# A change to a kernel

A Trainium2 kernel in Tile. Each change is traced through the code before it is run; then its result is given, and at the end why.

## The inputs

From the reference program:

~~~python
D_MODEL = 1024
BATCH = 1
SEQ = 256
DEPTH = 1
CHUNK = 64
N_META = 16
QBLK = 128
SB_HEADS = 8
SB_HEAD_DIM = D_MODEL // SB_HEADS
DF_HEADS = 8
DF_HEAD_DIM = D_MODEL // (2 * DF_HEADS)
SB_W = SB_HEADS * SB_HEAD_DIM
DF_QK_W = DF_HEADS * 2 * DF_HEAD_DIM
DF_V_W = DF_HEADS * 2 * DF_HEAD_DIM
IN_W = 3 * SB_W + 2 * DF_QK_W + DF_V_W
D_FF = -(-(8 * D_MODEL) // (3 * 256)) * 256
EPS = 1e-6
RET_HEADS = 4
RET_DK = 128
RET_DV = 256
RET_CHUNK = 128
ROPE_BASE = 10000.0
ATT_PATTERNS = ((128, 1), (512, 4), (2048, 16))
ATT_GROUPS = 3
ATT_HEADS_PER_GROUP = 4
ATT_HEADS = ATT_GROUPS * ATT_HEADS_PER_GROUP
ATT_DH = 128
ATT_QBLOCK = 128
REL_BUCKETS = 32
REL_MAX_EXACT = REL_BUCKETS // 2
REL_MAX_DIST = 2048
N_EXPERTS = 32
TOP_K = 4
D_EXPERT = D_MODEL
SWIGLU_LIMIT = 7.0
SWIGLU_ALPHA = 1.702
MOE_BLOCK = 128
GN_EPS = 1e-5
RET_QK_W = RET_HEADS * RET_DK
RET_V_W = RET_HEADS * RET_DV
ATT_W = ATT_HEADS * ATT_DH
ATT_OUT_W = ATT_HEADS_PER_GROUP * ATT_DH
IN_W_2 = 9728
def setup_inputs(seed=0):
    out = dict(first_inputs(seed))
    for name, value in second_inputs(seed + 1).items():
        if name != "x":
            out[name + "_2"] = value
    return out
def setup_inputs(seed=0):
    import zlib
    import numpy as np
    out = dict(_drawn_inputs(seed))
    spreads = {}
    factors = {'lam_q1': 3.159,
     'lam_k2': 6.636,
     'g_mix_2': 4.868,
     'rel_bias_2': 4.562,
     'g_ffn_2': 3.333,
     'b_router_2': 10.583,
     'b_mlp1_2': 8.0,
     'b_mlp2_2': 63.818,
     'g_final_2': 8.156}
    for name, (base, spread) in spreads.items():
        noise = np.random.default_rng([zlib.crc32(name.encode()), seed]).standard_normal(out[name].shape)
        drawn = base * np.exp(spread * noise) if base else spread * noise
        out[name] = __import__('jax').numpy.asarray(drawn.astype(out[name].dtype))
    for name, factor in factors.items():
        out[name] = (out[name] * factor).astype(out[name].dtype)
    return out
~~~

## The kernel

This version passes the check below. Parts that the changes do not touch are left out, as marked.

~~~python
import math
from contextlib import ExitStack
import ml_dtypes
import numpy as np
import concourse.bass as bass
import concourse.tile as tile
from concourse import mybir
from concourse._compat import with_exitstack
F32 = mybir.dt.float32
F32R = mybir.dt.float32r
BF16 = mybir.dt.bfloat16
I32 = mybir.dt.int32
U32 = mybir.dt.uint32
AF = mybir.ActivationFunctionType
ALU = mybir.AluOpType
AX = mybir.AxisListType
PSUM = bass.MemoryType.PSUM
P = 128
D = 1024
S = 256
NM = 16
L = NM + S
KT = D // P
EPS = 1e-6
NEG = -3.0e38
W = 2048
DENSE = [
# ... lines 28 to 31 left out
LAG = dict(el=3, bp=17, r1=40, wo=2, rg=12, ada=14, head=3, ffn=2, n2=2, n2b=4, sb0=3, sb1=6, df0=1, df1=3, df2=3, df3=4, df4=1, rt0=2, rt1=9, dl0=1, dl1=2, dl2=5, dl3=1)
LAG["in"] = 6
@with_exitstack
def tile_two_blocks(ctx, tc, A, out, dbg=None):
    nc = tc.nc
    mm = nc.tensor.matmul
    tr = nc.tensor.transpose
# ... lines 39 to 43 left out
    RING, SPL = 2, 3
    cst = ctx.enter_context(tc.tile_pool(name="cst", bufs=1))
    big = ctx.enter_context(tc.tile_pool(name="big", bufs=1))
    stage = ctx.enter_context(ExitStack())
    ring = stage.enter_context(tc.tile_pool(name="ring", bufs=RING))
    spl = stage.enter_context(tc.tile_pool(name="spl", bufs=SPL))
    tmp = stage.enter_context(tc.tile_pool(name="tmp", bufs=2))
    acc = stage.enter_context(tc.tile_pool(name="acc", bufs=4, space=PSUM))
    att = stage.enter_context(tc.tile_pool(name="att", bufs=4, space=PSUM))
    heads = ExitStack()
    hd = heads.enter_context(tc.tile_pool(name="hd", bufs=2, side="right"))
    def load(pool, name, shape, dt=F32, tag=None, q=None, src=None):
        t = pool.tile(list(shape), dt, tag=tag or "c_" + name, name="c_" + name)
        (q or nc.scalar).dma_start(t, A[name] if src is None else src)
        return t
    def bigt(name, n=S, dt=F32, k=KT, wide=False):
        if n > S or wide:
            return big.tile([P, k, n], dt, tag="c", name=name, bufs=3)
        return big.tile([P, k, n], dt, tag="b", name=name, bufs=8)
    def pair(name, n=S, wide=False):
        return bigt(name + "h", n, F32R, wide=wide), bigt(name + "l", n, F32R, wide=wide)
    def flat(name):
        return big.tile([P, 2048], F32, tag="b", name=name, bufs=8)
# ... lines 67 to 78 left out
    ones, tri, ident = (cst.tile([P, P], F32, tag="c_" + n, name=n) for n in ("ones", "tri", "ident"))
    c2 = cst.tile([P, KT], F32, name="c2")
    sub = cst.tile([P, 1], F32, name="sub")
    lamv = tmp.tile([P, 256], F32, tag="xg", name="lamv")
    sbm, sbn, dm = masks[:, 0, :], masks[:, 1, :], masks[:, 2, :]
    eps = cst.tile([P, 1], F32, name="eps")
    nc.vector.memset(eps, EPS)
    gneps = cst.tile([P, 1], F32, name="gneps")
    nc.vector.memset(gneps, 1e-5)
    tail = cst.tile([P, KT, P], F32R, tag="tail", name="tail")
    nc.vector.memset(tail.bitcast(F32), 0.0)
    warm = att.tile([P, 512], F32, tag="at", name="warm")
    for _ in range(3):
        mm(warm, eps.to_broadcast([P, P]), eps.to_broadcast([P, 512]), start=True, stop=True)
    def hilo(hi, lo, src, eng=None):
        act(hi, src, AF.Copy)
        (eng or nc.vector).tensor_sub(lo, src, hi.bitcast(F32))
    def hilo_gain(hi, lo, src, gain):
        act(hi, src, AF.Copy, scale=gain)
        stt(lo, src, gain, hi.bitcast(F32), op0=ALU.mult, op1=ALU.subtract)
    def rsqrt(out, src, tmp_, scale, bias, biasv):
        v, t = tmp_
        ts(v, src, scale, biasv, op0=ALU.mult, op1=ALU.add)
        act(out, src, AF.Ln, bias=bias, scale=scale)
        act(out, out, AF.Exp, scale=-0.5)
        nc.vector.tensor_mul(t, out, out)
        stt(t, t, -0.5, v, op0=ALU.mult, op1=ALU.mult)
        stt(out, t, 1.5, out, op0=ALU.add, op1=ALU.mult)
    plan, state = [], {"load": 0, "half": 0, "tick": 0}
    tiles, parts, sides = {}, {}, []
    def feed_loads(upto):
        while state["load"] <= min(upto, len(wops) - 1):
            i = state["load"]
            o = wops[i]
            t = ring.tile([P, W], F32, tag="w", name="w")
            n = o["nk"] * 256
            cut = range(0, n + 1, n // 4 if i < 2 else n)
            for z in range(len(cut) - 1):
                nc.sync.dma_start(t[:, cut[z]:cut[z + 1]], A[o["name"]][o["g"], o["c"], :, cut[z]:cut[z + 1]])
                if i == 0:
                    for k in ((2,), (4, 6), (), ())[z]:
                        nc.sync.dma_start(xr[:, k:k + 2, :], xsrc[:, k:k + 2, :])
            for c, name in ((ones, "ones"),) if i == 0 else ((tri, "tri"), (masks, "masks")) if i == 1 else \
                    ((c2, "c2"), (lamv, "lamv"), (sub, "sub"), (ident, "ident")) if i == 2 else ():
                nc.sync.dma_start(c, A[name])
            tiles[i] = t
            state["load"] += 1
    def feed_halves(upto, between=None):
        while state["half"] <= min(upto, len(hops) - 1):
# ... lines 128 to 131 left out
            hi = spl.tile([P, W // 2], F32R, tag="hi", name="hi")
            lo = spl.tile([P, W // 2], F32R, tag="lo", name="lo")
            for r in (slice(0, 512), slice(512, 1024)) if j < 4 else (slice(0, n),):
                hilo(hi[:, r], lo[:, r], tiles[i][:, k0 * 256 + r.start:k0 * 256 + r.stop])
                if between:
                    between()
            parts[j] = [z.rearrange("p (k c) -> p k c", c=256) for z in (hi, lo)]
            state["half"] += 1
            if k0 + nk == wops[i]["nk"]:
                del tiles[i]
                feed_loads(i + RING)
    def finish(g):
        for _ in g:
            pass
    def tick():
        state["tick"] += 1
        for s in list(sides):
            if s[0] <= state["tick"]:
                try:
                    s[0] = state["tick"] + next(s[1])
                except StopIteration:
                    sides.remove(s)
                break
    def side(gen, lag=1):
        sides.append([state["tick"] + lag, gen])
    def drain(*gens):
        while any(s[1] in gens for s in sides) if gens else sides:
            tick()
    def run_w(o):
# ... lines 161 to 163 left out
        if wide:
            ps = [acc.tile([P, 512], F32, tag="acc", name="ps")[:, :n] for _ in range(2)]
        else:
            bank = acc.tile([P, 2, 256], F32, tag="acc", name="ps")
# ... lines 168 to 182 left out
    def run_t(o):
# ... lines 184 to 186 left out
        banks = [acc.tile([P, 2, 256], F32, tag="acc", name="ps") for _ in range(-(-nb // 2))]
# ... lines 188 to 204 left out
    def w(name, g, mov, evac, n=S, c0=0, nk=8, c=0):
        plan.append(dict(run=run_w, name=name, g=g, c=c, nk=nk, mov=mov, evac=evac, n=n, c0=c0))
    def t_(name, g, mov, evac, starts):
        plan.append(dict(run=run_t, name=name, g=g, c=0, nk=8, mov=mov, evac=evac, starts=starts))
    def do(f):
        plan.append(f)
    cs = cst.tile([P, KT], F32, name="cs")
    def silu_c():
        act(cs, c2, AF.Exp, scale=-1.0)
        nc.vector.tensor_scalar_add(cs, cs, 1.0)
        nc.vector.reciprocal(cs, cs)
        nc.vector.tensor_mul(cs, cs, c2)
    mod = cst.tile([P, 48], F32, name="mod")
    def ada(g0, g1, every):
        late, more = [], bias_parts()
        for g in range(g0, g1):
# ... lines 221 to 225 left out
            s1 = tmp.tile([P, 256], F32, tag="ada", name="ada", bufs=3)
            for k0 in (0, 4):
                t = tmp.tile([P, 4, 256], F32, tag="wa", name="wa", bufs=1)
# ... lines 229 to 243 left out
    def ada_sum(g, s1):
        ps = att.tile([P, 512], F32, tag="at", name="aps")
        for m in range(2):
            mm(ps[:, m:m + 1], s1[:, m * P:(m + 1) * P], ones[:, 0:1], start=True, stop=True)
        nc.vector.tensor_add(mod[:, 2 * g:2 * g + 2], ps[:, 0:2], vec[:, V_BADA + 2 * g:V_BADA + 2 * g + 2])
    lam_init = 0.8 - 0.6 * math.exp(-0.3 * 0)
    nlam = cst.tile([P, 1], F32, name="nlam")
    gsub = cst.tile([P, 1], F32, name="gsub")
    def lam():
        lv = lamv.rearrange("p (a b c) -> p a b c", a=2, b=2)
        lp = tmp.tile([P, 2, 64], F32, tag="si", name="lp", bufs=4)
        nc.vector.tensor_mul(lp, lv[:, :, 0, :], lv[:, :, 1, :])
        ls = tmp.tile([P, 2], F32, tag="ls", name="ls")
        nc.vector.reduce_sum(ls, lp, axis=AX.X)
        act(ls, ls, AF.Exp)
        nc.vector.tensor_sub(nlam, ls[:, 1:2], ls[:, 0:1])
        nc.vector.tensor_scalar_add(nlam, nlam, -lam_init)
        nc.vector.tensor_scalar_mul(gsub, sub, 1.0 - lam_init)
    def sumsq(tag):
        return {"acc": None, "to": tag}
    def add_sq(q, sq, gain=None):
        first = q["acc"] is None
        if first:
# ... lines 267 to 273 left out
            nc.vector.tensor_copy(q["acc"], sq)
        if not first:
            (nc.vector if gain is None else nc.gpsimd).tensor_add(q["acc"], q["acc"], sq)
    def tot_sq(q, ps):
        for m in range(2):
            mm(ps, ones, q["acc"][:, m * 256:(m + 1) * 256], start=m == 0, stop=m == 1)
    def small(n, name):
        return [tmp.tile([P, n], F32, tag="sq", name=name) for _ in range(2)]
    st = {}
    def norm_in():
        h, l = pair("xn", L)
        st["xn"] = (h, l)
        a = tmp.tile([P, 2, L], F32, tag="wa", name="sqa", bufs=1)
# ... lines 287 to 297 left out
        def two():
            for k in (next(ks), next(ks)):
                hilo_gain(h[:, k, :], l[:, k, :], xr[:, k, :], vec[:, V_MIX + k:V_MIX + k + 1])
# ... lines 301 to 309 left out
    def in_factor(a):
        ss = att.tile([P, 512], F32, tag="at", name="ss")
# ... lines 312 to 327 left out
    def qkv(base, hp, scale, head):
        d = {}
        def q(ps):
            def f():
                d["q"] = hd.tile([P, 2, S], F32, tag="q", name="q", bufs=3)
                stt(d["q"], ps, scale, st["rs"], op0=ALU.mult, op1=ALU.mult)
            if "rs" in st:
                f()
            else:
                st["late"] = f
        def k(ps):
            d["k"] = hd.tile([P, 2, L], F32, tag="k", name="k", bufs=3)
            for m in range(2):
                nc.vector.tensor_mul(d["k"][:, m, :], ps[m], st["rsin"][:, :L])
        def v(banks):
            d["v"] = hd.tile([P, 3, 256], F32, tag="v", name="v", bufs=3)
            for i in range(3):
                act(d["v"][:, i, :], banks[i // 2][:, i % 2, :], AF.Copy, scale=st["rsin"][:, L + i:L + i + 1])
            a, b = (96, P) if head is sb_head else (0, NM)
            stt(d["v"][a:b, 2, :], banks[1][32:32 + b - a, 0, :], st["rsin"][a:b, L + 2:L + 3], d["v"][a:b, 2, :], op0=ALU.mult, op1=ALU.add)
            for j in range(2):
                side(head(2 * hp + j, d["q"][:, j, :], d["k"][:, j, :], d["v"][:, :, j * P:(j + 1) * P]), 1 + LAG["head"] * j)
# ... lines 350 to 352 left out
    def sb_head(h, q, k, v):
        z = att.tile([P, 512], F32, tag="at", name="z")
# ... lines 355 to 357 left out
        e = hd.tile([P, 416], F32, tag="p", name="e")
# ... lines 359 to 361 left out
        zs = hd.tile([P, 416], F32, tag="zs", name="zs")
        nc.vector.tensor_add(zs, z[:, :416], sbn)
        u = hd.tile([P, 416], F32, tag="u", name="u")
# ... lines 365 to 367 left out
        c = att.tile([P, 512], F32, tag="at", name="c")
# ... lines 369 to 377 left out
        o = att.tile([P, 512], F32, tag="at", name="o")
# ... lines 379 to 382 left out
    def df_head(h, q, k, v):
        slope = 2.0 ** (-(h + 1))
        p = hd.tile([P, 2, 416], F32, tag="p", name="p")
        sv = [att.tile([P, 512], F32, tag="at", name="s") for _ in range(2)]
# ... lines 387 to 394 left out
        mx = tmp.tile([P, 2, 2], F32, tag="mx", name="mx")
        l = tmp.tile([P, 2, 2], F32, tag="l", name="l")
# ... lines 397 to 408 left out
        t1 = att.tile([P, 512], F32, tag="at", name="t1")
        t2 = att.tile([16, 512], F32, tag="at", name="t2")
# ... lines 411 to 416 left out
        u1 = hd.tile([P, 384], F32, tag="zs", name="u1")
        u2 = hd.tile([16, 256], F32, tag="u", name="u2")
# ... lines 419 to 421 left out
        o = att.tile([P, 512], F32, tag="at", name="o")
# ... lines 423 to 426 left out
        sq = tmp.tile([P, S], F32, tag="sq", name="sq")
# ... lines 428 to 430 left out
        rs = tmp.tile([P, S], F32, tag="xg", name="rsd")
        act(rs, o[:, 256:512], AF.Ln, bias=eps, scale=1.0 / P)
        act(rs, rs, AF.Exp, scale=-0.5)
        on = tmp.tile([P, S], F32, tag="sq", name="on")
# ... lines 435 to 440 left out
    def branch(name, mov, key, nk=8):
        def first(c):
            def f(ps):
                if c == 0:
                    st[key] = bigt(key)
                (nc.scalar.copy if c % 2 else nc.vector.tensor_copy)(st[key][:, 2 * c:2 * c + 2, :], ps)
            return f
        for c in range(4):
            w(name, c, mov, first(c), nk=nk)
    def gate_op(c, i, key, mov, name, g0, factor, c0):
        def f(ps):
            t = tmp.tile([P, 2, S], F32, tag="si", name="gt", bufs=4)
            if factor:
                nc.vector.tensor_mul(t, ps, st["rs"])
            else:
                nc.scalar.copy(t, ps)
            st[key, c, i] = t
        w(name, g0 + 4 * i + c, mov, f, c0=c0)
# ... lines 459 to 476 left out
    def drain_names(f):
        while any(s[1].__name__ == f.__name__ for s in sides):
            tick()
    def close_heads(f):
        drain_names(f)
        heads.close()
# ... lines 483 to 488 left out
    def split_x(key, r, g0, gains):
        for m in range(2):
            j = r.start + m
            hilo_gain(st[key][0][:, j, :S], st[key][1][:, j, :S], x[:, j, :], gains[:, g0 + j:g0 + j + 1])
    def wout(c):
        def f(ps):
            if c == 0:
                st["hn"] = pair("hn", wide=True)
                st["q1"] = sumsq(sqa)
            r = slice(2 * c, 2 * c + 2)
            nc.vector.tensor_add(x[:, r, :], ps, x[:, r, :])
            split_x("hn", r, V_FFN, vec)
            sq = tmp.tile([P, 512], F32, tag="sq", name="sq")
            act(sq, x[:, r, :], AF.Square)
            add_sq(st["q1"], sq)
            if c == 3:
                side(ffn_norm(), LAG["ffn"])
        w("w_out", c, lambda: st["m1"], f)
    def ffn_norm():
        ss = att.tile([P, 512], F32, tag="at", name="ss")
        tot_sq(st["q1"], ss[:, :S])
        rs = rs0
        rsqrt(rs, ss[:, :S], small(S, "rs"), 1.0 / D, eps, EPS)
        st["rs"] = rs.unsqueeze(1).to_broadcast([P, 2, S])
        yield 1
# ... lines 514 to 517 left out
    def ffn(c3, c, n):
        def gt(ps):
            if c == 4 * c3:
                st["act", c3] = pair("ac")
            t = tmp.tile([P, 2, S], F32, tag="si", name="si", bufs=4)
            nc.vector.tensor_mul(t, ps, st["rs"])
            act(t, t, AF.Silu)
            st["si"] = t
        def up(ps):
            u = tmp.tile([P, 2, S], F32, tag="xg", name="up")
            nc.vector.tensor_mul(u, ps, st["rs"])
            nc.vector.tensor_mul(u, u, st["si"])
            j = (2 * c) % 8
            h, l = st["act", c3]
            hilo(h[:, j:j + 2, :], l[:, j:j + 2, :], u)
        w("w_ffn_gate", c, lambda: st["hn"], gt)
        w("w_ffn_up", c, lambda: st["hn"], up)
    def down(c3, c, n):
        def f(ps):
            r = slice(2 * c, 2 * c + 2)
            nc.vector.tensor_add(x[:, r, :], ps, x[:, r, :])
            if c3 == 2:
                if c == 0:
                    st["q2"], st["q3"] = sumsq(sqa), sumsq(sqb)
                    st["g3"] = cst.tile([P, KT], F32, name="gfin2")
                    nc.vector.tensor_mul(st["g3"], vec[:, V_FIN:V_FIN + 8], vec[:, V_FIN:V_FIN + 8])
                    gg = cst.tile([P, KT], F32, name="gg2")
# ... lines 545 to 548 left out
                    sh = tmp.tile([P, KT, 2], F32, tag="sh", name="sh", bufs=1)
# ... lines 550 to 553 left out
                sq = tmp.tile([P, 512], F32, tag="sq", name="sq")
# ... lines 555 to 573 left out
    def norm2(sq):
        nc.scalar.preload_act_table_set("natural_log_exp_and_others")
        ss = att.tile([P, 2, 256], F32, tag="at", name="ss")
# ... lines 577 to 611 left out
    def h2():
        while "h2ok" not in st:
            tick()
        return st["h2"]
    def rg_silu():
        for k in range(KT):
            g = st["rg"][:, k, :]
            act(g, g, AF.Silu, bias=st["shw"][:, k:k + 1])
            if k % 4 == 3 and k < 7:
                yield 1
        nc.scalar.preload_act_table_set("natural_log_exp_and_others")
        yield 1
    def open_heads():
        nonlocal hd
        hd = heads.enter_context(tc.tile_pool(name="hd2", bufs=2, side="right"))
        side(relpos())
    do(open_heads)
    for c in range(4):
        def rgs(ps, c=c):
            if c == 0:
                st["rg"] = bigt("rg")
            while "r2" not in st:
                tick()
            if c == 0:
                st["shw"] = tmp.tile([P, KT], F32, tag="shw", name="shw", bufs=1)
            for m in range(2):
                nc.vector.tensor_copy(st["shw"][:, 2 * c + m:2 * c + m + 1], ps[m][:, S:S + 1])
                nc.vector.tensor_mul(st["rg"][:, 2 * c + m, :], ps[m][:, :S], st["r2"][:, 0, :])
            if c == 3:
                side(rg_silu(), LAG["rg"])
        w("w_in_2", 8 + c, lambda: st["xg"], rgs, n=S + 2)
    rep = nc.dram_tensor("rel_rows", (12, P, 384), F32)
    scr = nc.dram_tensor("rel_scratch", (12, 384), F32)
    def relpos():
        relb = tmp.tile([32, 12], F32, tag="ls", name="relb")
        nc.scalar.dma_start(relb, A["relb"])
        hot = hd.tile([32, 384], F32, tag="p", name="hot")
        nc.scalar.dma_start(hot, A["hot"])
        rmask = hd.tile([12, 384], F32, tag="p", name="rmask")
        nc.scalar.dma_start(rmask, A["rmask"])
        yield 6
        rp = att.tile([P, 512], F32, tag="at", name="rp")
        mm(rp[:12, :384], relb, hot, start=True, stop=True)
        rv_ = hd.tile([12, 384], F32, tag="zs", name="rv_")
# ... lines 656 to 659 left out
    def dil_head(j, jj, q, k, v):
        p = hd.tile([P, 3, 384], F32, tag="p", name="p")
        s0 = att.tile([P, 512], F32, tag="at", name="s0")
        s1 = att.tile([P, 512], F32, tag="at", name="s1")
        s2 = att.tile([P, 512], F32, tag="at", name="s2")
# ... lines 665 to 673 left out
        mx = tmp.tile([P, 2], F32, tag="mx", name="mx")
        l = tmp.tile([P, 2], F32, tag="l", name="l")
# ... lines 676 to 686 left out
        o = att.tile([P, 512], F32, tag="at", name="o")
        for g in range(3):
            t = att.tile([P, 512], F32, tag="at", name="t")
            for i in range(3):
                tr(t[:, i * P:(i + 1) * P], p[:, g, i * P:(i + 1) * P], ident)
            u = hd.tile([P, 384], F32, tag="zs", name="u")
# ... lines 693 to 697 left out
    def dil_pair(jp):
        q, k, v = [], [], []
        def to(lst, tag, scale=None, last=False):
            def f(ps):
                n = L if tag == "k" else S
                y = hd.tile([P, 2, S] if tag != "v" else [P, 2, 256], F32, tag=tag, name=tag, bufs=3)
# ... lines 704 to 714 left out
        def bias():
            if jp == 0:
                at = bigt("at", S, F32R)
                st["at"] = at[:, 0:4, :], at[:, 4:8, :]
            for j in (2 * jp, 2 * jp + 1):
                b = hd.tile([P, 3, S], F32, tag="bias", name="bj")
                nc.gpsimd.dma_start(b, bass.AP(tensor=rep.ap().tensor, offset=127 + P * 384 * j, ap=[[383, P], [P * 384 * 4, 3], [1, S]]))
                st["bias", j] = b
# ... lines 723 to 730 left out
    def rot(d, key):
        def f(ps):
            if "rope" not in st:
                st["rope"] = tmp.tile([P, 2, S], F32, tag="sq", name="rope")
                nc.scalar.dma_start(st["rope"], A["rope"][:, 0:2, :])
            y = tmp.tile([P, 2, S], F32, tag="si", name=key, bufs=4)
            cosT, sinT = (st["rope"][:, i, :].unsqueeze(1).to_broadcast([P, 2, S]) for i in range(2))
            z = tmp.tile([P, 2, S], F32, tag="xg", name="rw")
            nc.vector.tensor_mul(z[0:64], ps[64:128], sinT[64:128])
            nc.vector.tensor_mul(z[64:128], ps[0:64], sinT[0:64])
            nc.vector.tensor_mul(y, ps, cosT)
            nc.vector.tensor_add(y, y, z)
            d[key] = y
        return f
    def ret_head(h, q, k, v):
        dec = st["dec"][:, h, :]
        rg = st["rg"]
        z = att.tile([P, 512], F32, tag="at", name="z")
        mm(z[:, 0:256], k[:, 0:128], q, start=True, stop=True)
        mm(z[:, 256:384], k[:, 128:256], q[:, 128:256], start=True, stop=True)
        s_ = hd.tile([P, 416], F32, tag="zs", name="s_")
# ... lines 752 to 754 left out
        y = att.tile([P, 512], F32, tag="at", name="y")
# ... lines 756 to 758 left out
        yn = hd.tile([P, 2, 256], F32, tag="p", name="yn")
        mv = tmp.tile([P, 2, 2], F32, tag="mx", name="mv")
        for i in range(2):
            sx = tmp.tile([P, 6], F32, tag="l", name="sx")
            nc.vector.bn_stats(sx, y[:, i * 256:(i + 1) * 256])
            nc.vector.bn_aggr(mv[:, i, :], sx)
        rsd = tmp.tile([P, 3, 2], F32, tag="ls", name="rsd")
# ... lines 766 to 769 left out
        t = att.tile([P, 2, 256], F32, tag="at", name="t")
# ... lines 771 to 774 left out
        o = tmp.tile([P, 2, S], F32, tag="xg", name="ro")
        nc.vector.tensor_mul(o, t, rg[:, r, :])
        hilo(st["rt"][0][:, r, :], st["rt"][1][:, r, :], o)
    def open_ret():
        nonlocal hd
        close_heads(dil_head)
        pools["mra"] = ctx.enter_context(tc.tile_pool(name="mra", bufs=3, side="right", reuse_waits="tile"))
        hd = heads.enter_context(tc.tile_pool(name="hd3", bufs=2, side="right", reuse_waits="tile"))
        mst["room"] = 6
        st["dec"] = hd.tile([P, 4, S], F32, tag="dec", name="dec", bufs=1)
        nc.scalar.dma_start(st["dec"], A["rope"][:, 2:6, :])
        st["rt"] = pair("rt", wide=True)
    def close_ret():
        close_heads(ret_head)
        pools["mrb"] = ctx.enter_context(tc.tile_pool(name="mrb", bufs=2, side="right", reuse_waits="tile"))
        mst["room"] = 8
# ... lines 791 to 795 left out
    for h in range(4):
        def rv(banks, h=h):
            v = hd.tile([P, 2, 256], F32, tag="v", name="v")
            nc.scalar.copy(v, banks[0])
            side(ret_head(h, rd[h // 2]["q"][:, h % 2, :], rd[h // 2]["k"][:, h % 2, :], v))
        t_("w_in_2", 4 + h, h2, rv, (0, P))
    branch("w_att_o_2", lambda: st["at"], "yat", 4)
# ... lines 803 to 808 left out
    def wo(c):
        def f(ps):
            r = slice(2 * c, 2 * c + 2)
            if c == 0:
                nc.scalar.preload_act_table_set("natural_log_exp_and_others")
                st["xg3"] = bigt("xg3", wide=True)
                st["rt_ps"] = acc.tile([P, 512], F32, tag="acc", name="rt_ps")
                st["hps"] = []
                st["macc"] = big.tile([P, 2, D], F32, tag="c", name="macc", bufs=3)
                gg = cst.tile([P, KT], F32, name="gg3")
# ... lines 819 to 824 left out
            for m in range(2):
                j = 2 * c + m
                act(st["xg3"][:, j, :], x[:, j, :], AF.Copy, scale=st["gg3"][:, j:j + 1])
            sq = tmp.tile([P, 2, S], F32, tag="xg", name="sq")
            nc.vector.tensor_mul(sq, x[:, r, :], x[:, r, :])
            side(wo_side(c, sq), LAG["wo"])
        w("w_o_2", c, lambda: st["m2"], f)
    def wo_side(c, sq):
        rp = st["rt_ps"]
        for m in range(2):
            for t in range(2):
                mm(rp[:, t:t + 1], sq[:, m, t * P:(t + 1) * P], ones[:, 0:1], start=c == 0 and m == 0 and t == 0,
                   stop=c == 3 and m == 1, skip_group_check=True)
        for m in range(2):
            for t in range(2):
                mm(rp[:, 64 + 32 * t:96 + 32 * t], st["xg3"][:, 2 * c + m, t * P:(t + 1) * P], st["wr"][:, 2 * c + m, :],
                   start=False, stop=c == 3 and m == 1, skip_group_check=True)
        hp = att.tile([P, 2, 256], F32, tag="at", name="hp")
        for t in range(2):
            for m in range(2):
                tr(hp[:, t, m * P:(m + 1) * P], st["xg3"][:, 2 * c + m, t * P:(t + 1) * P], ident)
        st["hps"].append(hp)
        yield 1
        xp = acc.tile([P, 2, 256], F32, tag="acc", name="xp")
        for t in range(2):
            for m in range(2):
                tr(xp[:, t, m * P:(m + 1) * P], x[:, 2 * c + m, t * P:(t + 1) * P], ident)
        nc.scalar.copy(st["macc"][:, :, c * 256:(c + 1) * 256], xp)
        yield 1
    brow = tmp.tile([1, 32], F32, tag="brow", name="brow", bufs=1)
    ecol = cst.tile([32, 1], F32, name="ecol")
    def moe_consts():
        q = nc.scalar
        m = cst.tile([P, 1024], F32, tag="tail", name="m")
        st["gtf"], st["iota"] = m[:, 0:512], m[:, 768:992]
        st["wr"] = wr = m[:, 512:768].rearrange("p (k e) -> p k e", k=KT)
        q.dma_start(wr, A["w_router_2"].rearrange("(k p) e -> p k e", p=P))
        q.dma_start(brow, A["brow"])
        q.dma_start(st["iota"], A["iota"])
        st["tris"] = cst.tile([P, P], F32, tag="c_tri", name="tris")
        q.dma_start(st["tris"], A["tris"])
        q.dma_start(ecol, A["ecol"])
    bsd = nc.dram_tensor("bias_parts", (96, 3 * D), BF16)
    sel = cst.tile([96, 32], BF16, name="sel")
    def bias_parts():
        nc.gpsimd.dma_start(sel, A["sel"])
        for c in range(6):
            c_ = slice(c * 512, (c + 1) * 512)
            b = tmp.tile([96, 512], F32, tag="wa", name="b", bufs=1)
            nc.gpsimd.dma_start(b, A["b12"][:, c_])
            r = tmp.tile([96, 512], BF16, tag="ada", name="r", bufs=3)
# ... lines 876 to 883 left out
    def diag(j, tag, bufs):
        dg = tmp.tile([P, 4, P], F32, tag=tag, name="dg", bufs=bufs)
        nc.gpsimd.tensor_mul(dg, ident.unsqueeze(1).to_broadcast([P, 4, P]), mod[:, j:j + 4].unsqueeze(2).to_broadcast([P, 4, P]))
        return dg.rearrange("p k c -> p (k c)")
    def moe_rows():
        shr = tmp.tile([P, D], F32, tag="wa", name="shr", bufs=1)
        st["shr"] = shr
        ps = att.tile([P, 512], F32, tag="at", name="ps")
        for k in range(KT):
            mm(ps[:, :32], mod[:, 24 + k:25 + k].to_broadcast([P, P]), st["wr"][:, k, :], start=k == 0, stop=False)
        mm(ps[:, :32], ones[0:1, :], brow, start=False, stop=True)
        shl = tmp.tile([P, 32], F32, tag="shl", name="shl", bufs=1)
        nc.vector.tensor_copy(shl, ps[:, :32])
        st["shl"] = shl
        yield 1
        st["dg"] = [diag(24 + 4 * g, "sq", 2) for g in range(2)]
        yield 1
    for c in range(4):
        wo(c)
    NE = 32
    seq = []
    for e in range(NE):
        seq += [(1, e, k) for k in range(KT)]
        if e > 0:
            seq += [(2, e - 1, k) for k in range(4)]
    seq += [(2, NE - 1, k) for k in range(4)]
    wt, mst = {}, {"load": 0, "used": 0, "room": 0}
    pools, own = {}, {}
    where = ["b"] * 3 + ["mra"] * 3 + ["mrb"] * 2 + ["b"] * 3 + ["mrc"] * 2 + ["mrd"] * 3 + ["c"] * 2 + ["mre"] * 2
    R = len(where)
    def mload(upto):
        while mst["load"] <= min(upto, len(seq) - 1):
            i = mst["load"]
            kind, e, k = seq[i]
            j = i % R
            if where[j] in "bc":
                if j not in own:
                    own[j] = big.tile([P, 2048], F32, tag=where[j], name="mw", bufs=8 if where[j] == "b" else 3)
                t = own[j]
            else:
                t = pools[where[j]].tile([P, 2048], F32, tag="mw", name="mw")
            src = A["w_mlp1_2"][e, k * P:(k + 1) * P, :] if kind == 1 else \
                A["w_mlp2_2"][e, k * 2 * P:(k + 1) * 2 * P, :].rearrange("(k p) n -> p k n", p=P)
            dst = t if kind == 1 else t.rearrange("p (k n) -> p k n", k=2)
            if i < len(seq) - 1:
                nc.sync.dma_start(dst, src)
            else:
                for kk in range(2):
                    nc.sync.dma_start(dst[:, kk], src[:, kk])
            wt[kind, e, k] = t
            mst["load"] += 1
    def take(*key):
        mst["used"] += 1
        return wt.pop(key)
    wops = [o for o in plan if isinstance(o, dict)]
    hops = []
    for i, o in enumerate(wops):
        o["half"] = len(hops)
        for k0 in range(0, o["nk"], 4):
            hops.append((i, k0, min(4, o["nk"] - k0)))
    feed_loads(RING - 1)
    for o in plan:
# ... lines 946 to 963 left out
    for g in range(2):
        ps = acc.tile([P, 512], F32, tag="acc", name="ps")
# ... lines 966 to 971 left out
    rp = st["rt_ps"]
    rstd = cst.tile([P, 3, 2], F32, name="rstd")
    rsqrt(rstd[:, 0, :], rp[:, 0:2], (rstd[:, 1, :], rstd[:, 2, :]), 1.0 / D, eps, EPS)
    lg = cst.tile([P, 2, 32], F32, name="lg")
    m8 = cst.tile([P, 2, 8], F32, name="m8")
    i8 = tmp.tile([P, 2, 8], U32, tag="i8", name="i8", bufs=1)
    if8 = tmp.tile([P, 2, 8], F32, tag="if8", name="if8", bufs=1)
    mask = cst.tile([P, 2, 32], F32, name="mask")
    rk = cst.tile([P, 2, 32], F32, name="rk")
    gate = lg
    oh = tmp.tile([P, 2, 4, 32], F32, tag="xg", name="oh")
# ... lines 983 to 985 left out
    for g in range(2):
        ps = acc.tile([P, 512], F32, tag="acc", name="ps")
# ... lines 988 to 997 left out
    cp_ = acc.tile([P, 512], F32, tag="acc", name="cp_")
# ... lines 999 to 1003 left out
    def token_rows(c, aside=False):
        r = slice(c * 256, (c + 1) * 256)
        for t in range(2):
            if aside:
                act(ht[:, t, r], st["hps"][c][:, t, :], AF.Copy, scale=rstd[:, 0, t:t + 1])
                nc.gpsimd.tensor_add(ht[:, t, r], ht[:, t, r], st["shr"][:, r])
            else:
                stt(ht[:, t, r], st["hps"][c][:, t, :], rstd[:, 0, t:t + 1], st["shr"][:, r], op0=ALU.mult, op1=ALU.add)
# ... lines 1012 to 1014 left out
    if dbg:
        dbg("xg", x)
        return
    macc, gtf = st["macc"], st["gtf"]
    iota1, iotad = iota[:, 32:96], iota[:, 96:224]
    def onehot(b, pool, tag="pg"):
        pg = pool.tile([P, 2, 2, 64], F32, tag=tag, name="pg", bufs=4 if tag == "si" else 1)
        for t in range(2):
            tt(pg[:, t], iota1.unsqueeze(1).to_broadcast([P, 2, 64]),
               rk[:, t, 2 * b:2 * b + 2].unsqueeze(2).to_broadcast([P, 2, 64]), op=ALU.is_equal)
        return pg
    def gather(b, pg, pool, tag):
        for d2 in range(2):
            ps = pool.tile([P, 512], F32, tag=tag, name="gps")
            for dd in range(4):
                d = 4 * d2 + dd
                for t in range(2):
                    mm(ps[:, dd * P:(dd + 1) * P], ht[:, t, d * P:(d + 1) * P],
                       pg[:, t].rearrange("p e s -> p (e s)"), start=t == 0, stop=t == 1)
            (nc.scalar.copy if d2 % 2 else nc.vector.tensor_copy)(xe[b % 2][:, 4 * d2:4 * d2 + 4, :].rearrange("p d n -> p (d n)"), ps)
            yield
    xeb = flat("xe")
    xe = [xeb[:, b * 1024:(b + 1) * 1024].rearrange("p (k n) -> p k n", k=KT) for b in range(2)]
    g0 = gather(0, onehot(0, tmp, "si"), acc, "acc")
    for c in range(1, 3):
        token_rows(c)
    finish(g0)
    stage.close()
    pools["mrc"] = ctx.enter_context(tc.tile_pool(name="mrc", bufs=2, reuse_waits="tile"))
    pools["mrd"] = ctx.enter_context(tc.tile_pool(name="mrd", bufs=3, reuse_waits="tile"))
    mt = ctx.enter_context(tc.tile_pool(name="mt", bufs=2, reuse_waits="tile"))
    pools["mre"] = ctx.enter_context(tc.tile_pool(name="mre", bufs=2, reuse_waits="tile"))
    pu = ctx.enter_context(tc.tile_pool(name="pu", bufs=2, space=PSUM, reuse_waits="tile"))
    pm = ctx.enter_context(tc.tile_pool(name="pm", bufs=4, space=PSUM, reuse_waits="tile"))
    mload(R - 1)
    bsp = mt.tile([96, 3 * D], BF16, tag="bsp", name="bsp", bufs=1)
    nc.gpsimd.dma_start(bsp, bsd.ap())
    nm = cst.tile([P, 2], F32, name="nm")
# ... lines 1053 to 1057 left out
    gs = cst.tile([P, 2], F32, name="gs")
# ... lines 1059 to 1061 left out
    offx = cst.tile([P, 16], F32, name="offx")
    itab = cst.tile([1, 17], I32, name="itab")
    def items_table():
        xp = pm.tile([P, 512], F32, tag="pm", name="xp")
        for t in range(2):
            mm(xp[:32, 0:1], mask[:, t, :], ones[:, 0:1], start=t == 0, stop=t == 1)
        ext = cst.tile([32, 4], F32, name="ext")
        for i in range(3):
            ts(ext[:, i:i + 1], xp[:32, 0:1], 64.0 * (i + 1), None, op0=ALU.is_gt)
        nc.vector.reduce_sum(ext[:, 3:4], ext[:, 0:3], axis=AX.X)
        ex = ext[:, 3:4]
        yield
        mm(xp[:32, 1:2], tris[:32, :32], ex, start=True, stop=True)
        cx = cst.tile([32, 2], F32, name="cx")
        nc.vector.tensor_copy(cx[:, 0:1], xp[:32, 1:2])
        nc.vector.tensor_add(cx[:, 1:2], cx[:, 0:1], ex)
        ohx = cst.tile([32, 2, 16], F32, name="ohx")
        ts(ohx[:, 0, :], iota[:32, 0:16], cx[:, 0:1], None, op0=ALU.is_ge)
        ts(ohx[:, 1, :], iota[:32, 0:16], cx[:, 1:2], None, op0=ALU.is_lt)
        nc.vector.tensor_mul(ohx[:, 0, :], ohx[:, 0, :], ohx[:, 1, :])
        ts(ohx[:, 1, :], iota[:32, 0:16], 1.0, cx[:, 0:1], op0=ALU.add, op1=ALU.subtract)
        stt(ohx[:, 1, :], ohx[:, 1, :], 64.0, ohx[:, 0, :], op0=ALU.mult, op1=ALU.mult)
        yield
        mm(xp[:, 16:32], ones[:32, :], ohx[:, 1, :], start=True, stop=True)
        mm(xp[:1, 32:48], ecol, ohx[:, 0, :], start=True, stop=True)
        mm(xp[:1, 48:49], ex, ones[:32, 0:1], start=True, stop=True)
        nc.vector.tensor_copy(offx, xp[:, 16:32])
        nc.vector.tensor_copy(itab, xp[:1, 32:49])
        yield
    def up_bias(u, sl):
        for c in range(2):
            for hf in range(2):
                mm(u[64 * hf:64 * hf + 64, c * 512:(c + 1) * 512], sl, bsp[:, hf * 1024 + c * 512:hf * 1024 + (c + 1) * 512],
                   start=False, stop=True)
    def up_k(u, xk, wcol, k):
        for c in range(2):
            for hf in range(2):
                mm(u[64 * hf:64 * hf + 64, c * 512:(c + 1) * 512], xk, wcol(hf, c), start=k == 0, stop=False)
    def glu(u):
        uv = u.rearrange("p (j c) -> p j c", c=2)
        g = uv[:, :, 0]
        nc.vector.tensor_scalar_min(g, g, 7.0)
        l = mt.tile([P, 512], F32, tag="lin", name="lin", bufs=1)
        ts(l, uv[:, :, 1], 7.0, -7.0, op0=ALU.min, op1=ALU.max)
        sg = mt.tile([P, 512], F32, tag="one", name="sig", bufs=1)
        act(sg, g, AF.Sigmoid, scale=1.702)
        stt(l, l, 1.0, g, op0=ALU.add, op1=ALU.mult)
        nc.vector.tensor_mul(l, l, sg)
        return l
    def turn(a, cols, own=None):
        ap = own[2] if own else pm.tile([P, 512], F32, tag="pm", name="ap")
        for i in range(4):
            tr(ap[:, i * P:(i + 1) * P], a[:, i * P:(i + 1) * P], ident)
        aT = own[0] if own else mt.tile([P, 512], F32, tag="aT", name="aT", bufs=1)
        nc.scalar.copy(aT, ap)
        gp = mt.tile([P, 2, P], F32, tag="one", name="gp", bufs=1)
        for t in range(2):
            ts(gp[:, t, :], iotad, cols[t][0], cols[t][1], op0=ALU.is_equal, op1=ALU.mult)
        gq = own[3] if own else pm.tile([P, 512], F32, tag="pm", name="gq")
        for t in range(2):
            tr(gq[:, t * P:(t + 1) * P], gp[:, t, :], ident)
        gT = own[1] if own else mt.tile([P, 256], F32, tag="gT", name="gT", bufs=1)
        nc.vector.tensor_copy(gT, gq[:, :256])
        return aT, gT
    def down_k(y, aT, wcol, k):
        a = aT[:, k % 4 * P + 64 * (k // 4):k % 4 * P + 64 * (k // 4) + 64]
        for hf in range(2):
            mm(y[64 * hf:64 * hf + 64, :], a, wcol(hf), start=k == 0, stop=False)
    def down_bias(y, sl, own=None):
        for hf in range(2):
            mm(y[64 * hf:64 * hf + 64, :], sl, bsp[:, 2048 + hf * 512:2048 + (hf + 1) * 512], start=False, stop=True)
        ys = own or mt.tile([P, 512], F32, tag="aT", name="ys", bufs=1)
        nc.vector.tensor_mul(ys, y, gtf)
        return ys
    def combine(ys, gT, own=None):
        for t in range(2):
            if own:
                cp = [own[t][:, 0:512], own[t][:, 512:1024]]
            else:
                cp = [pm.tile([P, 512], F32, tag="pm", name="cp") for _ in range(2)]
# ... lines 1142 to 1144 left out
            for hf in range(2):
                d = macc[:, t, hf * 512:(hf + 1) * 512]
                nc.vector.tensor_add(d, d, cp[hf])
            yield
    def sel_of(e):
        return sel[:, e:e + 1].to_broadcast([96, 64])
    def step(g):
        if g is not None:
            next(g, None)
    def turned(a, e, own=None):
        return turn(a, [(rk[:, t, e:e + 1], gate[:, t, e:e + 1]) for t in range(2)], own)
    def second(e, aT, gT, own=None, cps=None):
        y = pm.tile([P, 512], F32, tag="pm", name="y")
        for k2 in range(4):
            z = take(2, e, k2)
            for kk in range(2):
                down_k(y, aT, lambda hf: z[:, kk * D + hf * 512:kk * D + (hf + 1) * 512], 2 * k2 + kk)
            mload(mst["used"] + R - 1)
            yield
        st["comb"] = combine(down_bias(y, sel_of(e), own), gT, cps)
    def final_gain():
        v = lw[0]
        nc.gpsimd.dma_start(v[0:1, D:], A["g_final_2"])
        for g in range(2):
            r = slice(g * 512, (g + 1) * 512)
            ps = pm.tile([P, 512], F32, tag="pm", name="ps")
            mm(ps, ones[0:1, :], v[0:1, D + g * 512:D + (g + 1) * 512], start=True, stop=True)
            nc.scalar.copy(v[:, r], ps)
        return v[:, :D]
    lw = []
    a, comb, tab, gth, aT = None, None, items_table(), None, None
    for e in range(NE):
        u = pu.tile([P, 1024], F32, tag="u", name="u")
        xs = xe[e // 2 % 2][:, :, (e % 2) * 64:(e % 2) * 64 + 64]
        if e % 2 == 0 and e + 2 < NE:
            gth = gather(e // 2 + 1, onehot(e // 2 + 1, mt), pm, "pm")
        for k in range(KT):
            z = take(1, e, k)
            if e == NE - 1:
                lw.append(z)
            up_k(u, xs[:, k, :], lambda hf, c: z[:, hf * 1024 + c * 512:hf * 1024 + (c + 1) * 512], k)
            mload(mst["used"] + R - 1)
            if k in (1, 2):
                step(comb)
            if k == 5 and e > 0:
                aT = turned(a, e - 1)
            if k < 4:
                step(gth)
            elif e == 0:
                step(tab)
# ... lines 1195 to 1197 left out
        if last:
            gfin, xv = final_gain(), lw[2]
            pa, pb = (pu.tile([P, 1024], F32, tag="u", name="pe") for _ in range(2))
        if e > 0:
            for k2, _ in enumerate(second(e - 1, *aT)):
                if last and k2 == 1:
                    aT = turned(a, e, (xv[:, 0:512], xv[:, 512:768], pa[:, 0:512], pa[:, 512:768]))
            comb = st["comb"]
    y31 = second(NE - 1, *aT, own=xv[:, 1024:1536], cps=(pa, pb))
    for _ in range(3):
        next(y31)
        step(comb)
    items = nc.values_load(itab[0:1, 16:17], min_val=0, max_val=15)
    with tc.For_i(0, items, 1) as it:
        ex = nc.values_load(itab[0:1, bass.ds(it, 1)], engines=(mybir.EngineType.SP, mybir.EngineType.DVE), min_val=0, max_val=NE - 1)
        col = mt.tile([P, 2, 2], F32, tag="xcol", name="col", bufs=1)
        off = mt.tile([P, 1], F32, tag="xoff", name="off", bufs=1)
# ... lines 1215 to 1219 left out
        sl = mt.tile([96, 64], BF16, tag="xsl", name="sl", bufs=1)
        nc.vector.tensor_copy(sl, sel[:, bass.ds(ex, 1)].to_broadcast([96, 64]))
        pg = mt.tile([P, 2, 64], F32, tag="one", name="pgx", bufs=1)
# ... lines 1223 to 1237 left out
        aT, gT = turn(ax, [(col[:, t, 0:1], col[:, t, 1:2]) for t in range(2)], (lw[6][:, 512:1024], lw[6][:, 1024:1280], pa[:, 0:512], pa[:, 512:768]))
# ... lines 1239 to 1248 left out
    comb = st["comb"]
    ov = out.rearrange("o (t p) d -> p (o t) d", p=P)
    fs = cst.tile([P, 2, 4], F32, name="fs")
# ... lines 1252 to 1254 left out
    def scaled(t, engines):
        nc.vector.reciprocal(fs[:, t, 3:4], fs[:, t, 3:4])
        for r, mul in zip(halves, engines):
            mul(fg[t][:, r], fg[t][:, r], fs[:, t, 3:4])
            nc.sync.dma_start(ov[:, t, r], fg[t][:, r])
# ... lines 1260 to 1312 left out
def pack(w, nk):
    n = w.shape[1] // 256
    nch = -(-nk // 8)
    o = np.zeros((n, nch, P, 8, 256), w.dtype)
    for c in range(nch):
        m = min(8, nk - 8 * c)
        o[:, c, :, :m] = w[c * 1024:c * 1024 + m * P].reshape(m, P, n, 256).transpose(2, 1, 0, 3)
    return o.reshape(n, nch, P, W)
# ... lines 1321 to 1343 left out
def kernel(**inputs):
# ... lines 1345 to 1349 left out
    for name, v in layout(inputs).items():
        arrays[f"in_{name}_dram"] = v
        A[name] = nc.dram_tensor(f"in_{name}_dram", v.shape, mybir.dt.from_np(v.dtype), kind="ExternalInput").ap()
    out = nc.dram_tensor("out_0_dram", (1, S, D), F32, kind="ExternalOutput").ap()
# ... lines 1354 to 1358 left out
~~~

## The check

Each version is built for the chip and then run in the instruction-level simulator with its race detector on. The run must end, and the outputs must be finite and agree with the reference within bounds. A version can fail by a data race, a semaphore race, a deadlock, NaN or inf, wrong values, a read of memory that it has not written, or a refusal by the build. The simulator fills memory that was never written with NaN and refuses most reads of bytes that still belong to an earlier tile. Tile gives a tile its slot at its first write; tiles of one tag take their slots in the order in which the code first writes them, while other ready work may be reordered; a deadlock over slots is found when the kernel is built. The race detector takes semaphore waits and drains, with what follows from them, as order. Queue order serves between TensorE's matmuls and transposes, except in the row-tile case below; on another engine it does not order a compute instruction's write after an earlier compute instruction's read, whatever the distance. It also counts as data races, when nothing orders them, two engines on one PSUM bank and 32-partition quadrant, reads included; two matmuls from different row tiles of one tiling mode into one bank and quadrant; and two Pool instructions in which different Q7 cores both read or both write the same 16 partitions, the cores being counted from each operand's start partition. A wait on an engine's compute instruction covers its earlier compute instructions. Most reads of SBUF or PSUM bytes last written under another tensor's name are refused, padding included.

## Change 1, to the kernel above

~~~diff
--- before.py
+++ after.py
@@ -129,8 +129,7 @@
             i, k0, nk = hops[j]
             feed_loads(i)
             n = nk * 256
-            hi = spl.tile([P, W // 2], F32R, tag="hi", name="hi")
-            lo = spl.tile([P, W // 2], F32R, tag="lo", name="lo")
+            hi, lo = spl.tile([P, 2, W // 2], F32R, tag="hl", name="hl").rearrange("p i n -> i p n")
             for r in (slice(0, 512), slice(512, 1024)) if j < 4 else (slice(0, n),):
                 hilo(hi[:, r], lo[:, r], tiles[i][:, k0 * 256 + r.start:k0 * 256 + r.stop])
                 if between:
@@ -827,29 +826,27 @@
                 act(st["xg3"][:, j, :], x[:, j, :], AF.Copy, scale=st["gg3"][:, j:j + 1])
             sq = tmp.tile([P, 2, S], F32, tag="xg", name="sq")
             nc.vector.tensor_mul(sq, x[:, r, :], x[:, r, :])
-            side(wo_side(c, sq), LAG["wo"])
+            if c in (1, 2):
+                nc.gpsimd.tensor_add(st["sq"], st["sq"], sq)
+            else:
+                st["sq"] = sq
+            side(wo_side(c, st["sq"] if c > 1 else None), LAG["wo"])
         w("w_o_2", c, lambda: st["m2"], f)
     def wo_side(c, sq):
         rp = st["rt_ps"]
         for m in range(2):
             for t in range(2):
-                mm(rp[:, t:t + 1], sq[:, m, t * P:(t + 1) * P], ones[:, 0:1], start=c == 0 and m == 0 and t == 0,
+                mm(rp[:, 64 + 32 * t:96 + 32 * t], st["xg3"][:, 2 * c + m, t * P:(t + 1) * P], st["wr"][:, 2 * c + m, :],
+                   start=c == 0 and m == 0 and t == 0, stop=c == 3 and m == 1, skip_group_check=True)
+        for m in range(2 if sq is not None else 0):
+            for t in range(2):
+                mm(rp[:, t:t + 1], sq[:, m, t * P:(t + 1) * P], ones[:, 0:1], start=False,
                    stop=c == 3 and m == 1, skip_group_check=True)
-        for m in range(2):
-            for t in range(2):
-                mm(rp[:, 64 + 32 * t:96 + 32 * t], st["xg3"][:, 2 * c + m, t * P:(t + 1) * P], st["wr"][:, 2 * c + m, :],
-                   start=False, stop=c == 3 and m == 1, skip_group_check=True)
         hp = att.tile([P, 2, 256], F32, tag="at", name="hp")
         for t in range(2):
             for m in range(2):
                 tr(hp[:, t, m * P:(m + 1) * P], st["xg3"][:, 2 * c + m, t * P:(t + 1) * P], ident)
         st["hps"].append(hp)
-        yield 1
-        xp = acc.tile([P, 2, 256], F32, tag="acc", name="xp")
-        for t in range(2):
-            for m in range(2):
-                tr(xp[:, t, m * P:(m + 1) * P], x[:, 2 * c + m, t * P:(t + 1) * P], ident)
-        nc.scalar.copy(st["macc"][:, :, c * 256:(c + 1) * 256], xp)
         yield 1
     brow = tmp.tile([1, 32], F32, tag="brow", name="brow", bufs=1)
     ecol = cst.tile([32, 1], F32, name="ecol")
@@ -909,10 +906,10 @@
     seq += [(2, NE - 1, k) for k in range(4)]
     wt, mst = {}, {"load": 0, "used": 0, "room": 0}
     pools, own = {}, {}
-    where = ["b"] * 3 + ["mra"] * 3 + ["mrb"] * 2 + ["b"] * 3 + ["mrc"] * 2 + ["mrd"] * 3 + ["c"] * 2 + ["mre"] * 2
+    where = ["b"] * 3 + ["mra"] * 3 + ["mrb"] * 2 + ["b"] * 3 + ["mrc"] * 2 + ["mrd"] * 3 + ["c"] + ["mre"] * 2 + ["c"]
     R = len(where)
     def mload(upto):
-        while mst["load"] <= min(upto, len(seq) - 1):
+        while mst["load"] <= min(upto, mst["room"] - 1):
             i = mst["load"]
             kind, e, k = seq[i]
             j = i % R
@@ -1046,6 +1043,7 @@
     pools["mre"] = ctx.enter_context(tc.tile_pool(name="mre", bufs=2, reuse_waits="tile"))
     pu = ctx.enter_context(tc.tile_pool(name="pu", bufs=2, space=PSUM, reuse_waits="tile"))
     pm = ctx.enter_context(tc.tile_pool(name="pm", bufs=4, space=PSUM, reuse_waits="tile"))
+    mst["room"] = R - 1
     mload(R - 1)
     bsp = mt.tile([96, 3 * D], BF16, tag="bsp", name="bsp", bufs=1)
     nc.gpsimd.dma_start(bsp, bsd.ap())
@@ -1088,6 +1086,15 @@
         nc.vector.tensor_copy(offx, xp[:, 16:32])
         nc.vector.tensor_copy(itab, xp[:1, 32:49])
         yield
+    def residual():
+        for c in range(4):
+            xp = pm.tile([P, 2, 256], F32, tag="pm", name="xp")
+            for t in range(2):
+                for m in range(2):
+                    tr(xp[:, t, m * P:(m + 1) * P], x[:, 2 * c + m, t * P:(t + 1) * P], ident)
+            nc.scalar.copy(macc[:, :, c * 256:(c + 1) * 256], xp)
+            yield
+        mst["room"] = len(seq)
     def up_bias(u, sl):
         for c in range(2):
             for hf in range(2):
@@ -1172,7 +1179,7 @@
             nc.scalar.copy(v[:, r], ps)
         return v[:, :D]
     lw = []
-    a, comb, tab, gth, aT = None, None, items_table(), None, None
+    a, comb, tab, res, gth, aT = None, None, items_table(), residual(), None, None
     for e in range(NE):
         u = pu.tile([P, 1024], F32, tag="u", name="u")
         xs = xe[e // 2 % 2][:, :, (e % 2) * 64:(e % 2) * 64 + 64]
@@ -1188,10 +1195,10 @@
                 step(comb)
             if k == 5 and e > 0:
                 aT = turned(a, e - 1)
-            if k < 4:
+            if e == 0:
+                step(res if k < 5 else tab)
+            if 2 * (e % 2) <= k < 2 + 2 * (e % 2):
                 step(gth)
-            elif e == 0:
-                step(tab)
         up_bias(u, sel_of(e))
         a = glu(u)
         last = e == NE - 1
~~~

### Trace

1. The hunks, in order.
   - feed_halves: the separate `hi` and `lo` tiles (tags "hi", "lo", 4096 B each, 3 slots each) become one tag "hl" tile [P, 2, 1024] F32R, split by `rearrange("p i n -> i p n")`.
   - wo: the squares of c=1 and c=2 are added on Pool into `st["sq"]` (tag "xg", 2 slots), and wo_side gets a tile only for c=2 and c=3.
   - wo_side: the router matmuls (columns 64:128 of rt_ps) come first and hold the only `start`; column 0:2 matmuls follow. The xp transposes and the macc copy leave.
   - where/mload: ring index 16 is "c", 17 and 18 "mre", 19 "c". The cap becomes `mst["room"] - 1`.
   - After the pools open: `mst["room"] = R - 1`, then mload.
   - New `residual()`: x transposed through pm banks into macc, then room = len(seq).
   - Expert loop: `res` runs at k<5 of e=0, `tab` at k≥5, and gth in two steps.

2. Split tile. Bytes: 3 slots of 8192 B against 3 × (4096 + 4096), so the space is equal. Unpacking the [2, P, 1024] view yields two [P, 1024] views, hi at byte 0 and lo at byte 4096 of each partition. `hi[:, r]` and the later `z.rearrange("p (k c) -> p k c", c=256)` see unit step. Partitions remain the single stepping dim of each view once i is indexed, so the operand form is legal. Whether the builder lets a view be iterated is not shown; nothing printed contradicts it. One release now waits for both halves' readers. Could three slots then starve? Each half-step took one hi and one lo before, so the live count is still one pair per step. Closed.

3. Squares, by trip, with "xg" slots A and B.
   - c=0: sq0 in A, `st["sq"] = sq`, and the side gets None.
   - c=1: sq1 in B; Pool adds into A; B is released after that add; the side gets None.
   - c=2: sq2 needs a slot. A is live until c=2's matmuls. Would strict rotation give A and deadlock? Slots come from a free pool, and B is the free one, so sq2 takes B. Pool adds into A, and the side gets A = sq0+sq1+sq2.
   - c=3: sq3 takes B once it is free; `st["sq"]` is rebound, but c=2's generator already holds A.
   The totals are {0,1,2} + {3}, each square once. The Pool adds are fp32 SBUF operands on all 128 partitions, all starting at 0, so every Q7 core works on its own 16 partitions in both adds. The cross-engine edges DVE→Pool→PE are data dependencies that Tile turns into waits.

4. Written bits of rt_ps. The first matmul is now c=0, m=0, t=0 into 64:96 with start. The Trainium skill's PSUM page says that a start clears the bits of the whole 2 KiB bank over the written quadrants. Then 96:128 meets clear bits and overwrites; m=1 adds in both. At c=2, column 0 and column 1 (m=0) are still clear, since nothing wrote them, and overwrite; m=1 and c=3's four add. No second start hits this bank. Does anything read columns 0:2 before c=2? The printed reader is `rsqrt(rstd[:, 0, :], rp[:, 0:2], ...)` after the plan. Closed by that line.

5. Sides after the removed yield. wo_side has one fewer step per c, so ticks get lighter. hp still takes an att bank per c, four in all, held until token_rows. The removal frees acc banks and delays no earlier side, because tick serves the list in order. Among the waits that left with the block are xp's bank wait and x's read; the latter moves to residual.

6. x lives longer. Where is x? Its allocation is left out (67-78). xr is sliced alongside `h[:, k, :]` of width L=272, which fits a wide tile. Suppose it is in tag "c" (3 slots): x, xg3 and one more. Now the first writes run mw16, macc, mw19. At mload, mw16 takes the slot macc formerly took, or xg3's; macc takes the other, xg3's last reads being in wo_side before stage.close. mw19 needs x's slot. The cap keeps it from being issued before the residual code: room 19 gives i ≤ 18. If x instead has a place of its own, three permanent tiles (mw16, macc, mw19) fit the 3 slots after xg3. Whether x could be in tag "b" cannot be read from the printed lines; no fault is derived from it.

7. Residual trips in e=0, k order: up_k, mload, then step(res).
   - k=0..3: blocks c=0..3, each with four transposes into a pm bank and an ACT copy to `macc[:, :, c*256:(c+1)*256]`; 4×256 = D, so both t rows are fully written.
   - k=4: the generator resumes, sets room=384 (= 256+128 = len(seq)) and ends; `next(g, None)` absorbs this.
   - k=5: used=6, mload(25) loads 19..25. Index 19 waits only for x's transposes, issued by k=3. Indices 20..25 reuse j=0..5, whose z were consumed by up_k at k=0..5.
   Does PE need load 19 before k=3? It needs seq 0..3 there, all queued earlier on SP. No cycle.
   macc's first read is in combine, made at the end of e=1 and stepped in e=2, after the copies.

8. Table: items_table needs three resumptions. k=5,6,7 give exactly three, the last writing offx and itab. Its mask and tris inputs are already built.

9. Gather: two blocks, each fully evacuated before its yield. On even e the steps fall at k=0,1, so both blocks finish; on odd e, k=2,3 meet an exhausted generator. gather(1) writes xe[1] at e=0, read first at e=2. Later ones overwrite a half whose readers were in e-2 and e-1, tracked as write-after-read. At k=0 of e=0 the pm demand is one xp and one gps; at k=5 it is the tab xp alone. Four banks suffice, and each bank is evacuated without needing a later one.

10. Ring at the end. e=31 begins at 8+12·30 = 368, j=8, so lw[0..7] use j=8..15, unchanged by the swap. Items 376..379 use j=16..19 and 380..383 use j=0..3, so xv=lw[2] and lw[6] are not overwritten. The mre pool has two slots for j=17,18, as before for 18,19.

11. Cap on earlier calls. open_ret sets room 6 and close_ret 8, matching mra at j=3..5 and mrb at 6,7. A left-out call asking beyond `mst["room"]` would now only be deferred to a later mload, which catches up from `mst["load"]`. For "b" tiles this would change order, not count. `mst["used"]` is untouched.

12. Weighing. Sums, bits, loop counts and ring indices all agree. The riskiest new access is residual's late read of x together with macc's late first write in tag "c"; it is closed by `min(upto, mst["room"] - 1)` with room = R - 1 until the four copies are written. What remains is the unseen home of x and the iteration of a rearranged view. The forecast is that the version passes.

Verdict before the run: it passes the check (chance of passing: 82 in 100).

### Result

The version passed the check.

## Why change 1 passed

A near version deadlocked:

~~~text
DeadlockException: Deadlock detected!
Tile sq_9435 (needed by I-9436, InstTensorTensor from kernel.py::828) is waiting for a slot of tag 'sq' (without tag= or offset=, a tile's tag is its name) of pool 'tmp' (bufs=2); all of that tag's slots are held by dg_9316, dg_9318.
If the tiles on a line above must be live at the same time, raise bufs= for their tag or give some of them another tag.
  line 1361, in kernel: with _tile.TileContext(nc) as tc:
~~~

From that version to this one:

~~~diff
--- before.py
+++ after.py
@@ -825,5 +825,5 @@
                 j = 2 * c + m
                 act(st["xg3"][:, j, :], x[:, j, :], AF.Copy, scale=st["gg3"][:, j:j + 1])
-            sq = tmp.tile([P, 2, S], F32, tag="xg" if c in (0, 3) else "sq", name="sq")
+            sq = tmp.tile([P, 2, S], F32, tag="xg", name="sq")
             nc.vector.tensor_mul(sq, x[:, r, :], x[:, r, :])
             if c in (1, 2):
~~~

It holds because of `sq = tmp.tile([P, 2, S], F32, tag="xg", name="sq")`. The change keeps `st["sq"]` alive from c=0 until the c=2 matmuls. Each later square until then needs a second slot. In tag "xg" (2 slots), sq0 keeps one. The other serves sq1, then sq2, then sq3, because the Pool add that reads sq1 or sq2 frees it.

The near version put c=1 and c=2 in tag "sq". The message says `sq_9435`, needed by an `InstTensorTensor`, finds both slots of that tag held by `dg_9316` and `dg_9318`. These are the two tiles of `st["dg"] = [diag(24 + 4 * g, "sq", 2) for g in range(2)]` in `moe_rows`. The blocked write is the `nc.vector.tensor_mul` into sq, likely at c=1.

The readers of `dg` are not printed. Likely they are matmuls after the plan, in the `for g in range(2)` loop. They would follow the c=2 column-sum matmuls, which need the Pool sum of that very square, so the cycle closes.

The deciding rule comes from the stated check and the message: a tile needs a free slot of its tag at its first write. A build deadlock yields no program, so nothing would reach a chip.

The trace in hindsight. The forecast was right. Step 3 decided it: sq0 keeps one "xg" slot, and sq1, sq2 and sq3 pass through the other. It did not mention that `moe_rows` fills the neighbouring tag "sq", which is what makes the choice of tag matter. The recount gives R = 20, len(seq) = 384 and e=31 starting at 368, with j=8.

Step 6 guessed where x lives, step 2 whether the rearranged view can be unpacked, and step 11 what the left-out mload calls ask for. The pass settles that the unpacking builds and that tag "c" does not deadlock, but does not show where x lives. Step 12 named the late macc and x accesses as the riskiest, whereas the near version broke at the square's tag.

To carry over. When a change makes a temporary live across several trips, count its tag's slots at each trip's first write. Look also for tiles from other helpers, here `diag`, that hold the same tag until later code.
